# A change to a kernel

A Trainium2 kernel in Tile. Each change is traced through the code before it is run; then its result is given, and at the end why.

## The inputs

From the reference program:

~~~python
D_MODEL = 2048
BATCH = 1
SEQ = 256
DEPTH = 1
HEAD_DIM = 128
DIFF_HEADS = D_MODEL // 512
DIFF_V_DIM = 2 * HEAD_DIM
FOX_HEADS = D_MODEL // 256
Q_BLOCK = 128
ROPE_THETA = 10000.0
N_GROUPS = 4
EXPERTS_PER_GROUP = 8
N_EXPERTS = N_GROUPS * EXPERTS_PER_GROUP
TOP_K = 2
EXPERT_FF = D_MODEL // 4
MOE_BLOCK = 128
LN_EPS = 1e-5
DEEPNORM_ALPHA = (2 * DEPTH) ** 0.25
DEEPNORM_BETA = (8 * DEPTH) ** -0.25
DIFF_QK_COLS = DIFF_HEADS * 2 * HEAD_DIM
DIFF_V_COLS = DIFF_HEADS * DIFF_V_DIM
FOX_QK_COLS = FOX_HEADS * HEAD_DIM
FOX_V_COLS = FOX_HEADS * HEAD_DIM
GATE_COLS = 2 * D_MODEL
IN_SIZES = (DIFF_QK_COLS, DIFF_QK_COLS, DIFF_V_COLS, FOX_QK_COLS, FOX_QK_COLS, FOX_V_COLS, FOX_HEADS, GATE_COLS)
IN_COLS = sum(IN_SIZES)
IN_SPLITS = tuple(np.cumsum(IN_SIZES)[:-1].tolist())
VALUE_SEGMENTS = (2, 5)
kernel_name = "hybrid_diffattn_fox_hmoe_deepnorm"
~~~

The reference program's inputs, by name, type and shape:

~~~text
x: float32 [1, 256, 2048]
w_in: float32 [1, 2048, 10248]
b_forget: float32 [1, 8]
lam_q1: float32 [1, 128]
lam_k1: float32 [1, 128]
lam_q2: float32 [1, 128]
lam_k2: float32 [1, 128]
diff_norm_g: float32 [1, 4, 256]
w_proj_diff: float32 [1, 1024, 2048]
w_proj_fox: float32 [1, 1024, 2048]
w_out: float32 [1, 2048, 2048]
ln1_g: float32 [1, 2048]
ln1_b: float32 [1, 2048]
w_router_group: float32 [1, 2048, 4]
b_router_group: float32 [1, 4]
w_router_expert: float32 [1, 4, 2048, 8]
b_router_expert: float32 [1, 4, 8]
w_gate: float32 [1, 32, 2048, 512]
w_up: float32 [1, 32, 2048, 512]
w_down: float32 [1, 32, 512, 2048]
ln2_g: float32 [1, 2048]
ln2_b: float32 [1, 2048]
~~~

## The kernel

This version passes the check below. Parts that the changes do not touch are left out, as marked.

~~~python
import math
from collections import deque
from contextlib import ExitStack
import numpy as np
import concourse.bacc as bacc
import concourse.bass as bass
import concourse.tile as tile
from concourse import mybir
from concourse.bass_utils import run_bass_kernel_spmd
F32 = mybir.dt.float32
F32R = mybir.dt.float32r
BF = mybir.dt.bfloat16
I32 = mybir.dt.int32
AF = mybir.ActivationFunctionType
ALU = mybir.AluOpType
AX = mybir.AxisListType
PSUM = bass.MemoryType.PSUM
P = 128
S = 256
D = 2048
KD = D // P
HD = 128
IN_COLS = 10248
NE = 32
FF = 512
CAP = 64
MAXOV = 7
EPS = 1e-5
# ... lines 29 to 41 stand in the diff
    i = np.arange(P)
    c[:, C_ID:C_ID + P] = np.eye(P)
    c[:, C_TRI:C_TRI + P] = i[:, None] <= i[None, :]
    c[:, C_ONE:C_ONE + P] = 1.0
    c[:, C_IO1:C_IO1 + CAP] = 1 + np.arange(CAP)
# ... lines 47 to 52 stand in the diff
    ang = np.arange(S, dtype=np.float32)[:, None] * inv.astype(np.float32)[None, :]
    cos, sin = np.cos(ang).astype(np.float32), np.sin(ang).astype(np.float32)
    for t in range(2):
        q = slice(t * P, t * P + P)
        r[:, R_COS + t * P:R_COS + t * P + P] = np.concatenate([cos[q], cos[q]], 1)
        r[:, R_SIN + t * P:R_SIN + t * P + P] = np.concatenate([-sin[q], sin[q]], 1)
    return c, r
def bcast(ap, n):
    return bass.AP(tensor=ap.tensor, offset=ap.offset, ap=[[0, P], [1, n]])
class Fill:
    def __init__(self, width, apart):
        self.now, self.wait, self.live, self.width, self.apart, self.age = deque(), deque(), [], width, apart, 0
    def urgent(self, gen):
        self.now.append(gen)
    def add(self, gen):
        self.wait.append(gen)
# ... lines 69 to 75 left out
    def step_now(self):
        if self.now and not self._step(self.now[0]):
            self.now.popleft()
    def step_tasks(self):
        self.age += 1
        if self.wait and (not self.live or len(self.live) < self.width and self.age >= self.apart):
            self.live.append(self.wait.popleft())
            self.age = 0
        self.live = [g for g in self.live if self._step(g)]
# ... lines 85 to 95 left out
            self.step()
class Layer:
# ... lines 98 to 104 stand in the diff
        return self.small(*args, pool=self.tmpx, **kw)
    def rsqrt(self, v):
        self.nc.gpsimd.tensor_tensor(v, v, self.mhalf[:, :v.shape[-1]], op=ALU.pow)
        return v
    def stream(self, segs, lead, first):
# ... lines 110 to 119 stand in the diff
                else:
                    for j, m in ((0, 1), (1, 1), (2, 2)):
# ... lines 122 to 124 left out
        def split(t, src, n):
            nc.scalar.activation(t[:, 0, :, :n], src, AF.Copy)
            nc.vector.tensor_sub(t[:, 1, :, :n], src, t[:, 0, :, :n].bitcast(F32))
        def prep(h):
            i, j = divmod(h, 2)
# ... lines 130 to 136 stand in the diff
                        s["ahead"](k0 + 2 * j)
                    split(t, raws[i][:, 2 * j:2 * j + 2, :n], n)
                else:
                    for k in (0, 1) if j == 0 else (None,):
                        c = slice(0, 2) if k is None else slice(k, k + 1)
# ... lines 142 to 147 left out
        for i, (s, k0) in enumerate(plist):
            n, K = s["n"], s["K"]
            if k0 == 0:
                if s.get("before"):
                    s["before"]()
                s["ps"] = [self.pj.tile([P, 512], F32, name="pj", tag="pj", bufs=4) for _ in range(2)]
            if s.get("need"):
                s["need"](k0)
            for j in range(2):
                h = 2 * i + j
# ... lines 158 to 165 stand in the diff
                mm = nc.tensor.matmul
                ks = [(kk, k0 + 2 * j + kk, *s["lhs"](k0 + 2 * j + kk), slice(tt * P, tt * P + P), s["ps"][tt][:, :n]) for tt in range(2) for kk in range(2)]
# ... lines 168 to 184 left out
                if s.get("after"):
# ... lines 186 to 189 left out
            raws.pop(i)
    def load_x(self, k, m):
        (self.nc.sync if k > 3 else self.nc.scalar).dma_start(self.xn[k // 8][:, k % 8:k % 8 + m], self.a["xT"][:, k:k + m])
    def split_x(self, k, m=2):
        nc = self.nc
        c = slice(k % 8, k % 8 + m)
        x, h = self.xn[k // 8][:, c], self.xTh[k // 8][:, c]
        nc.scalar.activation(h, x, AF.Copy)
        nc.vector.tensor_sub(self.xTl[k // 8][:, c], x, h.bitcast(F32))
    def warm(self, n):
        o = self.at()
        for _ in range(n):
            self.nc.tensor.matmul(o[:, :2 * P], self.zero[:, :P], self.zero, start=True, stop=True)
    def x_lhs(self, k):
        return self.xTh[k // 8][:, k % 8], self.xTl[k // 8][:, k % 8]
    def at(self):
        return self.ps.tile([P, 512], F32, name="at", tag="at", bufs=3)
    def heads_task(self, rows, dst, h0, scale):
        nc = self.nc
        tr = None
        for t in range(3):
            if tr is not None:
                nc.scalar.activation(dst[:, h0:h0 + 4, (t - 1) * P:t * P], tr.rearrange("p (h d) -> p h d", h=4), AF.Copy, scale=scale)
            if t < 2:
                tr = self.at()
                for j in range(4):
                    nc.tensor.transpose(tr[:, j * P:(j + 1) * P], rows[t][:, j], self.ident)
                yield
    def rope_task(self, ps, dst, c, scale):
        nc = self.nc
        rot = []
        for t in range(2):
# ... lines 222 to 227 left out
            nc.vector.tensor_tensor(a, v, cos[:, None, :].to_broadcast([P, 4, HD]), op=ALU.mult)
# ... lines 229 to 234 left out
    def plain_task(self, ps, dst, c, scale):
        nc = self.nc
        rows = []
# ... lines 238 to 266 left out
    def diff_task(self, h, t):
# ... lines 268 to 292 left out
        of = self.att([P, S], "of", bufs=2)
        ss = self.att([P, 1], "ss", bufs=2)
        v = self.att([P, 1], "rv", bufs=2)
        nc.scalar.activation(of, o, AF.Square, accum_out=ss)
# ... lines 297 to 408 left out
    def mix_task(self, ps, n, which):
# ... lines 410 to 419 left out
        if which == 1:
            tr = None
            for t in range(3):
                yield
                if tr is not None:
                    k = 4 * n % 8
                    v = tr.rearrange("p (k q) -> p k q", k=4)
                    hi = self.mTh[n // 2][:, k:k + 4, (t - 1) * P:t * P]
                    nc.scalar.activation(hi, v, AF.Copy)
                    nc.vector.tensor_sub(self.mTl[n // 2][:, k:k + 4, (t - 1) * P:t * P], v, hi.bitcast(F32))
# ... lines 430 to 433 left out
    def router_prep(self):
# ... lines 435 to 437 left out
        for i in range(2):
            for j in (1, 0):
                m = self.small([P, 8, 36], "dg", bufs=1)
                nc.vector.tensor_tensor(m, w[:, 8 * i:8 * i + 8], b[:, j, 8 * i:8 * i + 8, None].to_broadcast([P, 8, 36]), op=ALU.mult)
                nc.vector.tensor_reduce(s[:, i, j], m.rearrange("p k e -> p e k"), axis=AX.X, op=ALU.add)
# ... lines 443 to 452 left out
    def load_xr(self, n):
        self.xr[n] = []
        for t in range(2):
            xr = self.small([P, 512], "sg", bufs=4)
            self.nc.sync.dma_start(xr, self.a["x"][0][t * P:(t + 1) * P, n * 512:(n + 1) * 512])
            self.xr[n].append(xr)
    def resid_task(self, ps, n):
# ... lines 460 to 462 left out
        for t in range(2):
            yield
            nc.vector.scalar_tensor_tensor(r[t], r[t], ALPHA, ps[t], op0=ALU.mult, op1=ALU.add)
# ... lines 466 to 476 left out
        for t in range(2):
            for k in range(4 * n, 4 * n + 4):
                nc.tensor.matmul(self.lg[:, t], rT[:, t, k % 4], self.gw[:, k], start=k + t == 0, stop=k + t == KD)
        for t in range(2 if n < 3 else 0):
            nc.scalar.activation(self.r_quarter(t, n), r[t].rearrange("p (c k) -> p k c", k=4), AF.Copy)
        if n < 2:
            self.load_xr(n + 2)
# ... lines 484 to 500 stand in the diff
        self.lam = self.small([P, 1], "lam", bufs=1)
        self.lamv = self.small([P, 4], "lamin", bufs=1)
        self.lnT = self.small([P, 2, KD], "lnT", bufs=1)
# ... lines 504 to 508 left out
        def lead(i):
            if i in (1, 2, 3):
                self.load_x(4 * i, 4)
            if i == 5:
                nc.sync.dma_start(self.rope, a["rope"])
                nc.sync.dma_start(self.cst, a["consts"])
            if i == 9:
                nc.sync.dma_start(self.dg, bcast(a["diff_norm_g"][0], 1024))
                nc.sync.dma_start(self.bf, bcast(a["b_forget"][0], 8))
# ... lines 518 to 523 left out
        def seg(w, n, K, lhs, done, **kw):
            segs.append(dict(w=w, n=n, K=K, lhs=lhs, done=done, **kw))
        def x_after(k):
            if k == KD - 2:
                nc.vector.tensor_copy(self.identb, self.ident)
                nc.vector.tensor_copy(self.maskb, self.rope[:, R_MASK:R_MASK + P])
        for c in range(2):
            seg(w5[c], 512, KD, self.x_lhs, lambda ps, c=c: fill.urgent(self.rope_task(ps, self.dq, c, SCALE)), ahead=self.split_x if c == 0 else None, after=x_after if c == 1 else None)
        for c in range(2):
            seg(w5[2 + c], 512, KD, self.x_lhs, lambda ps, c=c: fill.urgent(self.rope_task(ps, self.dk, c, 1.0)))
        for c in range(2):
# ... lines 535 to 543 stand in the diff
                for h in range(4):
                    for t in range(2):
# ... lines 546 to 550 left out
        for c in range(2):
            seg(w5[6 + c], 512, KD, self.x_lhs, lambda ps, c=c: fq_done(ps, c), before=start_fox if c == 0 else None)
        for c in range(2):
            seg(w5[8 + c], 512, KD, self.x_lhs, lambda ps, c=c: fill.urgent(self.plain_task(ps, self.fk, c, 1.0)))
        for c in range(3):
# ... lines 556 to 579 stand in the diff
            seg(w5[10 + n], 512, KD, self.x_lhs, lambda ps, n=n: fill.urgent(self.gate_task(ps, n, 0)))
            seg(wpd[n], 512, 8, lambda k: (self.ofh[:, k], self.ofl[:, k]),
                lambda ps, n=n: fill.urgent(self.mix_task(ps, n, 0)), before=start_u if n == 0 else None)
        for n in range(4):
            seg(w5[14 + n], 512, KD, self.x_lhs, lambda ps, n=n: fill.urgent(self.gate_task(ps, n, 1)), extra=ahead)
# ... lines 585 to 600 stand in the diff
                need=o_need if n == 0 else None, extra=o_extra)
        self.stream(segs, lead, first)
# ... lines 603 to 610 stand in the diff
    @staticmethod
    def late(e):
        if e < NE // 2 or e == NE - 1:
            return e - 3 if e % 2 and e > 1 else None
# ... lines 615 to 626 stand in the diff
                return
            src = next(self.src, None)
# ... lines 629 to 640 stand in the diff
        self.free.extend(self.used)
        self.used.clear()
# ... lines 643 to 652 stand in the diff
        self.norm = keep.tile([P, 2, 2], F32, name="norm")
        self.nbs = keep.tile([P, 2], F32, name="nbs")
# ... lines 655 to 662 left out
        L = self.small([P, 2, 36], "L", bufs=1)
        for t in range(2):
            nc.vector.scalar_tensor_tensor(L[:, t], self.gsum, nmu[:, t:t + 1], self.lg[:, t], op0=ALU.mult, op1=ALU.add)
        self.io1 = self.cst[:, C_IO1:C_IO1 + CAP]
        for t in range(2):
            nc.vector.scalar_tensor_tensor(L[:, t], L[:, t], rstd[:, t:t + 1], self.bsum, op0=ALU.mult, op1=ALU.add)
        self.q1 = keep.tile([P, 2, NE], F32, name="q1")
# ... lines 670 to 672 left out
    def norm_rows(self, t, n):
        nc = self.nc
        k = slice(4 * n, 4 * n + 4)
# ... lines 676 to 678 left out
        else:
            nc.scalar.activation(r, r, AF.Identity, scale=s, bias=b)
            nc.scalar.activation(self.rh[t][:, k], r, AF.Copy)
    def low_rows(self, t, n):
        k = slice(4 * n, 4 * n + 4)
        self.nc.vector.tensor_sub(self.rl[t][:, k], self.r_quarter(t, n), self.rh[t][:, k].bitcast(F32))
    def routing(self, L):
        nc, keep, small = self.nc, self.keep, self.small
# ... lines 687 to 691 left out
        nc.vector.tensor_reduce(gmax, L[:, :, 0:4], axis=AX.X, op=ALU.max)
        for t in range(2):
            nc.vector.scalar_tensor_tensor(r[:, t], L[:, t, 0:4], gmax[:, t:t + 1], self.cst[:, C_REV4:C_REV4 + 4], op0=ALU.is_equal, op1=ALU.mult)
        nc.vector.tensor_reduce(f, r, axis=AX.X, op=ALU.max)
        for t in range(2):
            nc.vector.tensor_scalar(pen[:, t], r[:, t], f[:, t:t + 1], -3.0e38, op0=ALU.is_lt, op1=ALU.mult)
        nc.vector.tensor_tensor(sel, L[:, :, 4:36].rearrange("p t (g e) -> p t g e", g=4), pen[:, :, :, None].to_broadcast([P, 2, 4, 8]), op=ALU.add)
        sel = sel.rearrange("p t g e -> p t (g e)")
        v = small([P, 2, 8], "v", bufs=1)
        key = small([P, 2, NE], "key", bufs=1)
        top = small([P, 2, 8], "top", bufs=1)
        M = small([P, 2, NE], "M", BF, bufs=1)
        E = [keep.tile([P, 2, NE], F32, name=f"E{i}") for i in range(2)]
        for t in range(2):
            nc.vector.max(v[:, t], sel[:, t])
        for t in range(2):
            nc.vector.scalar_tensor_tensor(key[:, t], sel[:, t], v[:, t, 1:2], self.cst[:, C_REV:C_REV + NE], op0=ALU.is_ge, op1=ALU.mult)
# ... lines 709 to 733 left out
    def choice_weights(self):
        nc, keep = self.nc, self.keep
# ... lines 736 to 741 left out
        nc.vector.tensor_reduce(gs, self.eg, axis=AX.X, op=ALU.add)
# ... lines 743 to 758 left out
    def gather(self, oh, xs, k, m=2, both=False):
# ... lines 760 to 774 left out
        at = self.flip = 1 - self.flip
# ... lines 776 to 806 left out
    def up(self, lhs, piece, release, hooks=()):
# ... lines 808 to 823 left out
    def room(self, name, shape):
# ... lines 825 to 838 left out
    def down(self, hs, piece, release, pT, cols, after=lambda i, t, c: None, first=False, inside=()):
        nc = self.nc
        def add(i, c, t, yh, yl):
# ... lines 842 to 844 left out
            a = self.acc[t][:, c]
# ... lines 846 to 849 left out
            self.after.append(lambda: after(i, t, c))
        for i, c in enumerate(cols):
# ... lines 852 to 855 left out
            else:
                w = [piece() for _ in hs]
            Y = self.ps.tile([P, 512], F32, name="Y", tag="Y", bufs=2)[:, :n]
            for k in range(4):
                for f in dict(inside).get((i, k), ()):
# ... lines 861 to 863 left out
                for j in range(2):
                    nc.tensor.matmul(Y[j * CAP:(j + 1) * CAP], hs[j % len(hs)][:, k], w[j % len(hs)][:, k * n:(k + 1) * n], start=k == 0, stop=k == 3)
# ... lines 866 to 870 left out
            for t in range(2):
                self.pend.append(lambda i=i, c=c, t=t, y=y: add(i, c, t, y[:, 0], y[:, 1]))
    def flush(self, n=1):
        for _ in range(n):
            if self.pend:
                self.pend.popleft()()
    def flush_after(self):
        while self.after:
            self.after.popleft()()
    def row(self, i):
        o = self.pt()
        self.nc.tensor.matmul(o, self.ident[:16, i:i + 1].to_broadcast([16, P]), self.rows, start=True, stop=True)
        return o
    def residual(self, n):
        nc = self.nc
        g, b = self.row(n), self.row(4 + n)
        for t in range(2):
            k = slice(4 * n, 4 * n + 4)
            v = self.work[:, t * 512:t * 512 + 512]
            a = self.acc[t][:, n * 512:(n + 1) * 512]
            nc.vector.tensor_tensor(v.rearrange("p (c k) -> p k c", k=4), self.rh[t][:, k].bitcast(F32), self.rl[t][:, k].bitcast(F32), op=ALU.add)
# ... lines 892 to 894 left out
    def moe(self):
        nc = self.nc
        self.slot, self.todo, self.after = {}, deque(), deque()
        pop = self.free.popleft
        groups = [(e, 4) for e in range(0, NE, 4)]
        nxt, rel = self.next_piece, self.release
# ... lines 901 to 917 stand in the diff
            for n in (2, 3):
# ... lines 919 to 931 stand in the diff
                for k in range(0, KD - 4, 2):
                    hooks[k + (k == 0)].append(lambda k=k, oh=oh, xs=xs: self.gather(oh, xs, k + 4, both=k > 0))
                hooks[1].append(later)
# ... lines 935 to 937 left out
                hooks[12].append(lambda: self.todo.extend(weights()))
            else:
                hooks[2].append(lambda: self.flush(2))
                for k in (1, 3, 4):
                    hooks[k].append(lambda: self.todo and self.todo.popleft()())
                hooks[6].append(lambda e=e - 1, Gs=Gs: h.__setitem__(e % 3, self.act(Gs, f"h{e % 3}", self.slot[e][0])))
            if last:
                m = groups[g + 1]
                noh = self.places(*m)
                nxs = new_xs()
# ... lines 948 to 961 stand in the diff
            if last:
                for k in range(8, KD, 2):
                    self.gather(noh, nxs, k)
                self.todo.extend(self.spread(noh, *m))
                g, xs = g + 1, nxs
            f = self.late(e)
            if f is not None:
                inside = {(0, 2): [lambda Gs=Gs: h.__setitem__(f % 3, self.act(Gs, "wr1", self.slot[NE - 1][0]))]} if e == NE - 1 else {}
                hs = [h[f % 3], h[(f + 1) % 3]]
                self.down(hs, nxt, rel, self.slot[f][1], QUARTERS, first=f == 0, inside=inside)
            if e == 28:
                self.ln2_rows()
        self.tail([h[(NE - 2) % 3], h[(NE - 1) % 3]])
    def overflow_tables(self):
        nc, keep, small = self.nc, self.keep, self.small
        c = self.pt()
        for t in range(2):
            for i, E in enumerate((self.E0, self.E1)):
                nc.tensor.matmul(c[:NE, 0:1], E[:, t], self.ones[:, 0:1], start=t + i == 0, stop=t + i == 2)
        n = small([NE, 1], "ovn", bufs=1)
        nb = small([NE, 1], "ovb", bufs=1)
        nc.vector.tensor_copy(n, c[:NE, 0:1])
        nc.vector.tensor_scalar(nb, n, float(CAP), None, op0=ALU.is_gt)
        for i in (2, 3):
            nc.vector.scalar_tensor_tensor(nb, n, float(CAP * i), nb, op0=ALU.is_gt, op1=ALU.add)
        c = self.pt()[:, :2 * NE].rearrange("p (t e) -> p t e", t=2)
        nbb = nb[:, 0:1].to_broadcast([NE, P])
        nc.tensor.matmul(c[:, 0], nbb, self.cst[:NE, C_TRI:C_TRI + NE], start=True, stop=True)
        nc.tensor.matmul(c[:, 1], nbb, self.cst[:NE, C_ID:C_ID + NE], start=True, stop=True)
        room = self.room("Gs", [P, 512])
        end, q, m = (room[:, 64 * i:64 * i + 64].rearrange("p (t e) -> p t e", t=2) for i in range(3))
        base = room[:, 192:192 + NE]
        cmp = room[0:1, 256:512].rearrange("p (i e) -> p i e", i=8)
        nc.vector.tensor_copy(end, c)
        nc.vector.tensor_tensor(base, end[:, 0], end[:, 1], op=ALU.subtract)
        nc.vector.scalar_tensor_tensor(q, base[:, None, :].to_broadcast([P, 2, NE]), float(CAP), self.q1, op0=ALU.mult, op1=ALU.add)
        nc.vector.tensor_scalar(q, q, float(CAP), None, op0=ALU.subtract)
        nc.vector.scalar_tensor_tensor(q, self.q1, float(CAP), q, op0=ALU.is_gt, op1=ALU.mult)
        self.ov = keep.tile([P, 2, 2], F32, name="ov")
        for s, E in enumerate((self.E0, self.E1)):
            nc.vector.tensor_tensor(m, E, q, op=ALU.mult)
            nc.vector.tensor_reduce(self.ov[:, s], m, axis=AX.X, op=ALU.add)
# ... lines 1004 to 1033 stand in the diff
            p0 = self.room("sil", [P, 2, 2 * CAP]).rearrange("p s (t c) -> p s t c", t=2)
            nc.vector.memset(pv, 0.0)
            for t in range(2):
                for s in range(2):
                    nc.vector.tensor_scalar(p0[:, s, t], self.io1, self.ov[:, s, t:t + 1], None, op0=ALU.is_equal)
                    nc.vector.scalar_tensor_tensor(pv[:, t, 0], p0[:, s, t], self.w[:, s, t:t + 1], pv[:, t, 0], op0=ALU.mult, op1=ALU.add)
                nc.vector.tensor_tensor(oh[:, t, 0], p0[:, 0, t], p0[:, 1, t], op=ALU.add)
# ... lines 1041 to 1047 stand in the diff
            self.weigh(pv, wr)
            pT = self.turned(oh, 0, 2)
            Gs = self.up(lambda k: xs[:, k, :CAP], lambda: next(src), lambda: None)
            h = self.act(Gs, "h0", wr[:, :CAP])
            self.down([h], lambda: next(src), lambda: None, pT[:, 0], QUARTERS)
            self.flush(2)
            for t in range(2):
                for i, c in enumerate(LAST):
                    nc.vector.bn_stats(self.stats[:, t, i], self.acc[t][:, c])
# ... lines 1057 to 1070 stand in the diff
            self.flush()
            self.flush_after()
        self.ln2()
        self.overflow()
    def ln2(self):
# ... lines 1076 to 1086 left out
        turned = self.res[1].rearrange("p (k q) -> p k q", k=8)
        x = self.res[2].rearrange("p (t c) -> p t c", t=2)
        for n in range(2):
            c = slice(n * 512, n * 512 + 512)
            for t in range(2):
                nc.scalar.activation(x[:, t, c], self.acc[t][:, c], AF.Identity, scale=rstd[:, t:t + 1], bias=nbs[:, t:t + 1])
# ... lines 1093 to 1101 left out
        for n in range(2):
            for t in range(2):
                r = self.res[0][:, n * 1024 + t * 512:n * 1024 + (t + 1) * 512]
                nc.vector.scalar_tensor_tensor(r, self.acc[t][:, 1024 + n * 512:1536 + n * 512], nmu[:, t:t + 1], self.gb2[:, 0, n], op0=ALU.add, op1=ALU.mult)
                nc.vector.scalar_tensor_tensor(r, r, rstd[:, t:t + 1], self.gb2[:, 1, n], op0=ALU.mult, op1=ALU.add)
        for n in range(2):
            for t in range(2):
                nc.sync.dma_start(self.out["out"][t * P:(t + 1) * P, n * 512:(n + 1) * 512], self.res[0][:, n * 1024 + t * 512:n * 1024 + (t + 1) * 512])
            for k in (4 * n, 4 * n + 2):
                nc.sync.dma_start(self.out["outT"][:, k:k + 2], turned[:, k:k + 2])
def build(nc, tc, a, out, stop=None):
    L = Layer(nc, tc, a, out, stop)
    with ExitStack() as ctx:
        L.pool = lambda name, ctx=ctx, **kw: ctx.enter_context(tc.tile_pool(name=name, bufs=1, reuse_waits="tile", **kw))
        L.keep, L.big = L.pool("keep"), L.pool("big")
        ctx.enter_context(tc.manual_schedule())
        L.src, L.wq, L.free, L.used, L.pf, L.spare, L.turn, L.scratch, L.flip, L.pend = L.order(), deque(), deque(), deque(), 0, 0, 0, None, 0, deque()
        L.cst = L.keep.tile([P, C_ALL], F32, name="cst")
        L.mhalf = L.keep.tile([P, 2], F32, name="mhalf")
        nc.vector.memset(L.mhalf, -0.5)
        L.scratr = L.keep.tile([P, 1536], F32R, name="scratr")
        L.dram = L.pool("dram", ctx, space=bass.MemoryType.DRAM)
        L.lnK = L.keep.tile([P, 2, KD], F32, name="lnK")
        L.lnP = L.keep.tile([P, 2, KD], F32, name="lnP")
        with ExitStack() as first:
            L.tmp = L.pool("tmpa", first, side="right")
            L.pj, L.ps = L.pool("psp", first, space=PSUM), L.pool("psa", first, space=PSUM)
# ... lines 1129 to 1138 stand in the diff
            L.trib = L.tmp.tile([P, 2 * P], BF, name="trib")
            L.lg = L.ps.tile([P, 2, 36], F32, name="lg")
            L.rope = L.tmpx.tile([P, R_ALL], F32, name="rope")
            L.zero = L.tmp.tile([P, 2 * P], BF, name="zero")
            L.identb = L.tmpx.tile([P, P], BF, name="identb")
            L.maskb = L.tmpx.tile([P, P], BF, name="maskb")
# ... lines 1145 to 1165 stand in the diff
    a["w_in3"] = packed(w_in[:, 5120:6152], 344)
# ... lines 1167 to 1174 stand in the diff
    a["ln1_kp"] = np.ascontiguousarray(gb.reshape(2, KD, P).transpose(2, 0, 1))
    a["ln2_kp"] = np.ascontiguousarray(np.stack([f("ln2_g")[0], f("ln2_b")[0]]).reshape(2, KD, P).transpose(2, 0, 1))
    a["ln1_pk"] = np.ascontiguousarray(gb.reshape(2, 4, P, 4).transpose(2, 0, 1, 3).reshape(P, 2, KD))
    return a
def kernel(**inputs):
    arrays = inputs_of(inputs)
    nc = bacc.Bacc("TRN2", target_bir_lowering=False, num_devices=1, dynamic_dma_scratch_size=1024)
    a = {n: nc.dram_tensor(n, v.shape, mybir.dt.from_np(v.dtype), kind="ExternalInput").ap() for n, v in arrays.items()}
    out = {n: nc.dram_tensor(n, v, F32, kind="ExternalOutput").ap() for n, v in (("out", (S, D // 2)), ("outT", (P, 8, S)))}
    with tile.TileContext(nc) as tc:
        build(nc, tc, a, out)
    res = run_bass_kernel_spmd(nc, [arrays], core_ids=[0])
    first = res.results[0]["outT"].transpose(2, 1, 0).reshape(S, D // 2)
    return np.concatenate([first, res.results[0]["out"]], 1).reshape(1, S, D)
~~~

## The check

Each version is built for the chip and then run in the instruction-level simulator with its race detector on. The run must end, and the outputs must be finite and agree with the reference within bounds. A version can fail by a data race, a semaphore race, a deadlock, NaN or inf, wrong values, a read of memory that it has not written, or a refusal by the build. The simulator fills memory that was never written with NaN and refuses most reads of bytes that still belong to an earlier tile. Tile gives a tile its slot at its first write; tiles of one tag take their slots in the order in which the code first writes them, while other ready work may be reordered; a deadlock over slots is found when the kernel is built. The race detector takes semaphore waits and drains, with what follows from them, as order. Queue order serves between TensorE's matmuls and transposes, except in the row-tile case below; on another engine it does not order a compute instruction's write after an earlier compute instruction's read, whatever the distance. It also counts as data races, when nothing orders them, two engines on one PSUM bank and 32-partition quadrant, reads included; two matmuls from different row tiles of one tiling mode into one bank and quadrant; and two Pool instructions in which different Q7 cores both read or both write the same 16 partitions, the cores being counted from each operand's start partition. A wait on an engine's compute instruction covers its earlier compute instructions. Most reads of SBUF or PSUM bytes last written under another tensor's name are refused, padding included.

## Change 1, to the kernel above

~~~diff
--- before.py
+++ after.py
@@ -29,13 +29,13 @@
 QUARTERS = [slice(0, 512), slice(512, 1024), slice(1024, 1536), slice(1536, 2048)]
 LAST = [slice(0, 256), slice(256, 768), slice(768, 1280), slice(1280, 1792), slice(1792, 2048)]
 SCRATCH = {"Gs": 0, "sil": 0, "w1e": 1024, "st": 256, "h0": 512, "h1": 768, "h2": 1024, "wr0": 1280, "wr1": 1536}
-EXTRA = ("ex0", "ex1", "ex2", "ex3", "ex4")
+EXTRA = ("ex0", "ex1", "ex2")
 ALPHA = 2.0 ** 0.25
 LAM_INIT = 0.8 - 0.6 * math.exp(-0.3 * 0)
 SCALE = HD ** -0.5
 NEG = -1.0e30
 C_ID, C_TRI, C_ONE, C_IO1 = 0, 128, 256, 384
-C_REV4, C_REV, C_IO8, C_ALL = 448, 452, 484, 492
+C_REV4, C_REV, C_IO8, C_INC, C_ALL = 448, 452, 484, 492, 524
 R_COS, R_SIN, R_MASK, R_ALL = 0, 256, 512, 640
 def shape_constants():
     c = np.zeros((P, C_ALL), np.float32)
@@ -47,6 +47,7 @@
     c[:, C_REV4:C_REV4 + 4] = 4 - np.arange(4)
     c[:, C_REV:C_REV + NE] = (NE - np.arange(NE)) / 64
     c[:, C_IO8:C_IO8 + 8] = np.arange(8)
+    c[:, C_INC:C_INC + NE] = np.where(np.arange(NE) % 2, 1023, 1)
     r = np.zeros((P, R_ALL), np.float32)
     r[:, R_MASK:R_MASK + P] = np.where(i[None, :] <= i[:, None], 0.0, NEG)
     inv = np.float32(10000.0) ** (-np.arange(0, HD, 2, dtype=np.float32) / np.float32(HD))
@@ -98,7 +99,10 @@
     def __init__(self, nc, tc, a, out, stop=None):
         self.nc, self.tc, self.a, self.out, self.stop = nc, tc, a, out, stop
     def big_tile(self, tag, shape, dtype, name=None):
-        return (self.last if tag in EXTRA[3:] else self.extra if tag in EXTRA else self.big).tile(shape, dtype, tag=tag, name=name or tag, bufs=1)
+        return (self.exw if tag == "exw" else self.last if tag == EXTRA[1] else self.extra if tag in EXTRA else self.big).tile(shape, dtype, tag=tag, name=name or tag, bufs=1)
+    def two(self, tag, shape, dtype, name=None):
+        t = self.big_tile(tag, [P, 2, 2048], dtype, name)
+        return [t[:, i] if len(shape) == 1 else t[:, i].rearrange("p (a b) -> p a b", b=shape[1]) for i in range(2)]
     def small(self, shape, name, dtype=F32, bufs=None, pool=None):
         return (pool or self.tmp).tile(shape, dtype, name=name, tag=name, **({"bufs": bufs} if bufs else {}))
     def att(self, *args, **kw):
@@ -110,10 +114,13 @@
         nc = self.nc
         plist = [(s, k0) for s in segs for k0 in range(0, s["K"], 4)]
         raws, hls = {}, {}
+        ww, hl = self.two("ww", [4, 512], F32), self.two("hl", [2048], F32R)
+        raw_room = [ww[1], self.strm.tile([P, 4, 512], F32, name="w1", tag="w1"), ww[0]]
+        hl_room = [v.rearrange("p (a b c) -> p a b c", a=2, b=2) for v in hl] + [self.strm.tile([P, 2, 2, 512], F32R, name="hl2", tag="hl2")]
         def load(i):
             if i < len(plist):
                 s, k0 = plist[i]
-                r = self.big_tile(f"w{i % 3}", [P, 4, 512], F32, name="raw")
+                r = raw_room[i % 3]
                 if i:
                     lead(i)
                     nc.sync.dma_start(r[:, :, :s["n"]], s["w"][k0 // 4])
@@ -130,7 +137,7 @@
             if i < len(plist):
                 s, k0 = plist[i]
                 n = s["n"]
-                t = self.big_tile(f"hl{h % 3}", [P, 2, 2, 512], F32R, name="hl")
+                t = hl_room[h % 3]
                 hls[h] = t
                 if i:
                     if s.get("ahead"):
@@ -158,8 +165,9 @@
                 prep(h + 2)
                 if j == 0:
                     load(i + 3)
-                    if i + 3 >= len(plist):
-                        self.free.append(f"w{i % 3}")
+                    if i + 2 == len(plist):
+                        assert i % 3 == 0
+                        self.free.append("ww")
                     if s.get("extra"):
                         s["extra"]()
                 t = hls.pop(h)
@@ -484,17 +492,15 @@
     def phase_a(self):
         nc, a = self.nc, self.a
         w5, w3 = a["w_in5"], a["w_in3"]
-        B = self.big_tile
+        B = self.two
         self.fill = fill = Fill(2, 5)
         self.sg, self.xr, self.ck = {}, {}, {}
         self.ident = self.cst[:, C_ID:C_ID + P]
         self.ones = self.cst[:, C_ONE:C_ONE + P]
-        self.xn = [B(g, [P, 8, S], F32, name="xn") for g in ("fq", "fk")]
-        self.xTh = [B(f"xTh{i}", [P, 8, S], F32R) for i in range(2)]
-        self.xTl = [B(f"xTl{i}", [P, 8, S], F32R) for i in range(2)]
-        self.dq = B("dq", [P, 8, S], F32)
-        self.dk = B("dk", [P, 8, S], F32)
-        self.dv = B("dv", [P, 2, 1024], F32)
+        self.xn = B("fqk", [8, S], F32, name="xn")
+        self.xTh, self.xTl = B("xTh", [8, S], F32R), B("xTl", [8, S], F32R)
+        self.dq, self.dk = B("dqk", [8, S], F32)
+        self.dv, self.fv = B("dfv", [2, 1024], F32)
         self.dg = self.small([P, 1024], "dg", bufs=1)
         self.bf = self.small([P, 8], "bf", bufs=1)
         self.br = self.small([P, 36], "br", bufs=1)
@@ -535,9 +541,8 @@
             seg(w5[4 + c], 512, KD, self.x_lhs, lambda ps, c=c: fill.urgent(self.v_task(ps, self.dv, c)))
         def start_fox():
             fill.add(self.lam_task())
-            self.fq, self.fk = B("fq", [P, 8, S], F32), B("fk", [P, 8, S], F32)
-            self.fv = B("fv", [P, 2, 1024], F32)
-            self.ofh, self.ofl = B("of0", [P, 8, S], F32R, name="ofh"), B("of1", [P, 8, S], F32R, name="ofl")
+            self.fq, self.fk = B("fqk", [8, S], F32)
+            self.ofh, self.ofl = B("of", [8, S], F32R)
         def fq_done(ps, c):
             fill.urgent(self.plain_task(ps, self.fq, c, SCALE))
             if c == 0:
@@ -556,24 +561,23 @@
             seg(w3[c], 344, KD, self.x_lhs, lambda ps, c=c: fv_done(ps, c))
         def start_u():
             fill.drain_tasks()
-            self.m = [B("dq", [P, D], F32, name="m0"), B("dk", [P, D], F32, name="m1")]
-            self.foh, self.fol = B("fo0", [P, 8, S], F32R, name="foh"), B("fo1", [P, 8, S], F32R, name="fol")
+            self.m = B("dqk", [D], F32, name="m")
+            self.foh, self.fol = B("fo", [8, S], F32R)
             for g in range(4):
                 for t in range(2):
                     fill.add(self.fox_task(g, t))
         def start_f():
             fill.drain_tasks()
-            self.mTh = [B("fq", [P, 8, S], F32R, name="mTh"), B("fk", [P, 8, S], F32R, name="mTh")]
-            self.mTl = [B("dv", [P, 8, S], F32R, name="mTl"), B("fv", [P, 8, S], F32R, name="mTl")]
+            self.mTh, self.mTl = B("fqk", [8, S], F32R, name="mTh"), B("dfv", [8, S], F32R, name="mTl")
             self.gw = self.small([P, KD, 36], "gw", bufs=1)
             nc.sync.dma_start(self.gw, a["w_r"])
             fill.add(self.router_prep())
             nc.gpsimd.tensor_copy(self.trib, self.cst[:, C_TRI:C_TRI + S])
             self.swap_pools()
-            self.free.extend(EXTRA[:3])
+            self.free.append(EXTRA[0])
         def ahead():
             self.pf += 1
-            if self.pf % 2 == 0:
+            if self.pf % 4 == 0:
                 self.load_expert(1)
         wpd, wpf, wo = a["w_proj_diff"], a["w_proj_fox"], a["w_out"]
         for n in range(4):
@@ -585,16 +589,22 @@
             seg(wpf[n], 512, 8, lambda k: (self.foh[:, k], self.fol[:, k]),
                 lambda ps, n=n: fill.urgent(self.mix_task(ps, n, 1)), before=start_f if n == 0 else None, extra=ahead)
         def start_o():
-            self.r = [B(g, [P, 2, KD // 2, P], F32, name="r") for g in ("of0", "of1")]
-            self.free.extend(("xTl0", "xTl1", "xTh0", "xTh1"))
+            self.r = [v.rearrange("p (t k) q -> p t k q", t=2) for v in B("of", [KD, P], F32, name="r")]
+            self.free.extend(("xTl", "xTh"))
+            self.work = self.big_tile(EXTRA[2], [P, D], F32, name="work")
+            self.rows = self.work[:16, 1024:1536]
+            nc.sync.dma_start(self.rows, a["ln_rows"])
+            nc.gpsimd.tensor_scalar(self.rows[:8], self.rows[:8], ALPHA, None, op0=ALU.mult)
         def o_need(k0):
             if k0 == 12:
                 fill.drain()
-                self.free.extend(("dq", "dk", "fo0", "fo1"))
+                self.free.extend(("dqk", "fo"))
                 self.load_xr(0)
                 self.load_xr(1)
         def o_extra():
-            self.load_expert(1)
+            self.pf += 1
+            if self.pf % 2 == 0:
+                self.load_expert(1)
         for n in range(4):
             seg(wo[n], 512, KD, lambda k: (self.mTh[k // 8][:, k % 8], self.mTl[k // 8][:, k % 8]),
                 lambda ps, n=n: fill.urgent(self.resid_task(ps, n)), before=start_o if n == 0 else None,
@@ -603,8 +613,8 @@
         fill.drain()
     def order(self):
         for e in range(NE):
-            for j in range(8):
-                yield self.a["w_up" if j % 2 else "w_gate"][0, e].rearrange("(j p k) c -> j p k c", p=P, k=4)[j // 2]
+            for j in range(4):
+                yield self.a["w_gu"][e, j]
             if self.late(e) is not None:
                 yield from self.order_down(self.late(e))
         yield from self.order_down(NE - 2)
@@ -615,12 +625,13 @@
         return e - 2 if e % 2 == 0 and e < NE - 2 else None
     def order_down(self, e):
         if e == NE - 2:
-            for i in range(8):
-                yield self.a["w_down_end"][i].rearrange("p (k c) -> p k c", c=512)
+            yield self.a["w_down_ends"][0]
+            for i in range(3):
+                yield self.a["w_down_end"][i]
+            yield self.a["w_down_ends"][1]
         else:
             for c in range(4):
-                for i in (e, e + 1):
-                    yield self.a["w_down"][i, c]
+                yield self.a["w_dn"][e // 2, c]
     def load_expert(self, n):
         for _ in range(n):
             if len(self.free) <= self.spare:
@@ -629,12 +640,16 @@
             if src is None:
                 return
             tag = self.free.popleft()
-            t = self.big_tile(tag, [P, 2048], F32, name="we")
-            self.nc.sync.dma_start(t[:, :4 * src.shape[2]].rearrange("p (k c) -> p k c", k=4), src)
-            self.wq.append((t, tag))
+            t = self.big_tile(tag, [P, 4096], F32, name="we")
+            n = src.shape[1]
+            self.nc.sync.dma_start(t[:, :n], src)
+            if n == 4096:
+                self.wq.append((t[:, :2048], None))
+            self.wq.append((t[:, n - 2048:n], tag))
     def next_piece(self):
         t, tag = self.wq.popleft()
-        self.used.append(tag)
+        if tag:
+            self.used.append(tag)
         return t
     def release(self):
         n = len(self.used)
@@ -643,10 +658,10 @@
         self.load_expert(n)
     def ln1(self):
         nc, keep = self.nc, self.keep
-        self.free.append("hl2")
+        self.swap_stream()
+        self.free.append("exw")
         self.load_expert(len(self.free))
-        self.rh = [self.big_tile(g, [P, KD, P], F32R, name="rh") for g in ("fq", "fk")]
-        self.rl = [self.big_tile(g, [P, KD, P], F32R, name="rl") for g in ("dv", "fv")]
+        self.rh, self.rl = self.two("fqk", [KD, P], F32R, name="rh"), self.two("dfv", [KD, P], F32R, name="rl")
         mv = self.small([P, 2, 2], "mv", bufs=1)
         for t in range(2):
             nc.vector.bn_aggr(mv[:, t], self.stats[:, t])
@@ -901,17 +916,16 @@
         self.scratch = self.small([P, 1792], "scratch", bufs=1)
         self.yt = self.small([P, 2, 512], "yt", F32R, bufs=1)
         oh = self.oh
+        room = self.two("hl", [KD // 2, 4 * CAP], F32, name="xs")
         def new_xs():
-            x = [self.big_tile(f"hl{i}", [P, KD // 2, 4 * CAP], F32, name="xs") for i in range(2)]
+            x = room
             return lambda k: x[k // 8][:, k % 8]
         xs = new_xs()
         self.gather(oh, xs, 0, m=1)
         self.gather(oh, xs, 1, m=1)
         for t in range(2):
             self.low_rows(t, 1)
-        self.free.append("of0")
         self.gather(oh, xs, 2)
-        self.load_expert(1)
         for t in range(2):
             self.norm_rows(t, 2)
         def later():
@@ -919,13 +933,13 @@
                 for t in range(2):
                     nc.scalar.activation(self.rh[t][:, 4 * n:4 * n + 4], self.r_quarter(t, n), AF.Copy)
                     self.low_rows(t, n)
-            self.free.append("of1")
+            self.free.append("of")
             self.load_expert(1)
         g, h, Gs = 0, [None] * 3, None
         for e in range(NE):
             e0, n = groups[g]
             j = e % 2
-            self.spare = {2: 2, 5: 1, 28: 1, 31: 3}.get(e, 0)
+            self.spare = {2: 1, 28: 1, 31: 1}.get(e, 0)
             hooks = {k: [] for k in range(KD)}
             last = e == e0 + n - 1 and e < NE - 1
             if e == 0:
@@ -948,14 +962,9 @@
                 for k in range(0, 8, 2):
                     hooks[8 + k].append(lambda k=k, noh=noh, nxs=nxs: self.gather(noh, nxs, k))
             if e == 3:
-                self.acc = [self.big_tile(pop(), [P, D], F32, name="acc") for _ in range(2)]
+                self.acc = self.two(pop(), [D], F32, name="acc")
             if e == 4:
                 hooks[8].append(self.overflow_tables)
-            if e == 6:
-                self.work = self.big_tile(pop(), [P, D], F32, name="work")
-                self.rows = self.work[:16, 1024:1536]
-                nc.sync.dma_start(self.rows, self.a["ln_rows"])
-                nc.gpsimd.tensor_scalar(self.rows[:8], self.rows[:8], ALPHA, None, op0=ALU.mult)
             if e in (9, 10, 13, 14):
                 hooks[8].append(lambda n=(e - 9) // 4 * 2 + (e - 9) % 4: self.residual(n))
             Gs = self.up(lambda k: xs(k)[:, (e - e0) * CAP:(e - e0 + 1) * CAP], nxt, rel, hooks)
@@ -1004,30 +1013,31 @@
         nc.vector.tensor_tensor(cmp, end[0:1, 0, None, :].to_broadcast([1, 8, NE]), self.cst[0:1, C_IO8:C_IO8 + 8, None].to_broadcast([1, 8, NE]), op=ALU.is_le)
         ef = small([1, 8], "ovf", bufs=1)
         nc.vector.tensor_reduce(ef, cmp, axis=AX.X, op=ALU.add)
-        self.ovi = keep.tile([1, 16], I32, name="ovi")
+        self.ovi = keep.tile([1, 24], I32, name="ovi")
         nc.vector.tensor_scalar(self.ovi[:, 0:8], ef, float(NE - 1), None, op0=ALU.min)
         nc.vector.tensor_copy(self.ovi[:, 8:9], end[0:1, 0, NE - 1:NE])
+        nc.vector.tensor_tensor(cmp, cmp, self.cst[0:1, None, C_INC:C_INC + NE].to_broadcast([1, 8, NE]), op=ALU.mult)
+        nc.vector.tensor_reduce(ef, cmp, axis=AX.X, op=ALU.add)
+        nc.vector.tensor_scalar(self.ovi[:, 16:24], ef, 15361.0, None, op0=ALU.min)
     def overflow(self):
         nc, tc = self.nc, self.tc
-        tags = [self.free.popleft() for _ in range(6)]
+        tags = [self.free.popleft() for _ in range(3)]
         n = nc.values_load(self.ovi[0:1, 8:9], min_val=0, max_val=MAXOV)
         with tc.For_i(0, n, 1) as b:
             e = nc.values_load(self.ovi[0:1, bass.ds(b, 1)], min_val=0, max_val=NE - 1, engines=[mybir.EngineType.SP])
+            d = nc.values_load(self.ovi[0:1, bass.ds(b + 16, 1)], min_val=0, max_val=15361, engines=[mybir.EngineType.SP])
             def pieces():
-                i = 0
+                up, down = self.a["w_gu"].rearrange("e j p c -> (e j p) c"), self.a["w_dn"].rearrange("e j p (i c) -> (e j p i) c", i=2)
                 for j in range(4):
-                    for name in ("w_gate", "w_up"):
-                        w = self.a[name][0].rearrange("e d c -> (e d) c")[bass.ds(e * D, D), :].rearrange("(j p k) c -> j p k c", j=4, p=P)[j]
-                        t = self.big_tile(tags[i % 4], [P, 2048], F32, name="we")
-                        i += 1
-                        nc.sync.dma_start(t.rearrange("p (k c) -> p k c", k=4), w)
-                        yield t
+                    t = self.two(tags[j % 2], [2048], F32, name="we")
+                    for i in range(2):
+                        nc.sync.dma_start(t[i], up[bass.ds(e * 512 + j * P, P), i * 2048:i * 2048 + 2048])
+                        yield t[i]
                 for j in range(4):
-                    w = self.a["w_down"].rearrange("e j p k c -> (e j p) k c")[bass.ds(e * 512 + j * P, P)]
-                    t = self.big_tile(tags[i % 4], [P, 2048], F32, name="we")
-                    i += 1
-                    nc.sync.dma_start(t.rearrange("p (k c) -> p k c", k=4), w)
-                    yield t
+                    if j % 2 == 0:
+                        t = self.two(tags[j // 2], [2048], F32, name="we")
+                    nc.sync.dma_start(t[j % 2], down[bass.ds(d + j * 256, P, 2)])
+                    yield t[j % 2]
             src = pieces()
             oh = self.scratr[:, :512].rearrange("p (t a s) -> p t a s", t=2, a=4)[:, :, :2]
             pv = self.small([P, 2, 2, CAP], "pw", bufs=1)
@@ -1041,7 +1051,7 @@
                 nc.vector.tensor_scalar(oh[:, t, 1], p0[:, 0, t], 0.0, None, op0=ALU.mult)
             nc.vector.tensor_scalar(self.ov, self.ov, float(CAP), None, op0=ALU.subtract)
             oh = self.scratr[:, :512].rearrange("p (t s) -> p t s", t=2)[:, :, :P]
-            xs = self.big_tile(tags[5], [P, KD, P], F32, name="xs")
+            xs = self.big_tile(tags[2], [P, KD, P], F32, name="xs")
             for k in range(0, KD, 2):
                 self.gather(oh, lambda k: xs[:, k], k)
             wr = self.room("wr0", [P, 2 * CAP])
@@ -1057,14 +1067,15 @@
             self.ln2()
     def ln2_rows(self):
         nc = self.nc
-        self.gb2 = self.big_tile(self.free.popleft(), [P, 2, 2, 512], F32, name="gb2")
+        t = self.two(self.free.popleft(), [D], F32, name="gb2")
+        self.gb2, self.res = t[0].rearrange("p (i n c) -> p i n c", i=2, n=2), [t[1]]
         for i in range(2):
             for n in range(2):
                 nc.scalar.activation(self.gb2[:, i, n], self.row(10 + 4 * i + n), AF.Copy)
     def tail(self, hs):
         nc = self.nc
         self.stats = self.room("st", [P, 2, len(LAST) * 6]).rearrange("p t (c s) -> p t c s", s=6)
-        self.res = [self.big_tile(self.free.popleft(), [P, D], F32, name="res") for _ in range(3)]
+        self.res += self.two(self.free.popleft(), [D], F32, name="res")
         self.spare = 0
         self.down(hs, self.next_piece, self.release, self.slot[NE - 1][1], LAST, lambda i, t, c: nc.vector.bn_stats(self.stats[:, t, i], self.acc[t][:, c]))
         for _ in range(2):
@@ -1129,10 +1140,16 @@
             with ExitStack() as att:
                 L.tmpx = L.pool("tmpx", att)
                 after = att.pop_all()
+            with ExitStack() as st:
+                L.strm = L.pool("strm", st, side="right")
+                behind = st.pop_all()
+            def swap_stream():
+                behind.close()
+                L.exw = L.pool("exw", ctx)
             def swap_pools():
                 after.close()
                 L.extra = L.pool("extra", ctx)
-            L.swap_pools = swap_pools
+            L.swap_pools, L.swap_stream = swap_pools, swap_stream
             L.gsum = L.tmp.tile([P, 36], F32, name="gsum")
             L.bsum = L.tmp.tile([P, 36], F32, name="bsum")
             L.stats = L.tmp.tile([P, 2, 4, 6], F32, name="stats")
@@ -1145,21 +1162,22 @@
             L.phase_a()
             L.ln1()
         L.last = L.pool("last", ctx)
-        L.free.extend(EXTRA[3:])
-        L.load_expert(2)
+        L.free.append(EXTRA[1])
+        L.load_expert(1)
         L.tmp, L.ps = L.pool("tmpm", side="right"), L.pool("psm", space=PSUM)
         L.moe()
 def packed(w, n):
     return np.ascontiguousarray(w.reshape(-1, 4, P, w.shape[1] // n, n).transpose(3, 0, 2, 1, 4))
 def inputs_of(inputs):
     f = lambda n: np.ascontiguousarray(np.asarray(inputs[n]))
-    a = {n: f(n) for n in ("x", "b_forget", "diff_norm_g", "w_proj_diff", "w_proj_fox", "w_out", "w_gate", "w_up", "w_down")}
+    a = {n: f(n) for n in ("x", "b_forget", "diff_norm_g", "w_proj_diff", "w_proj_fox", "w_out")}
     a["consts"], a["rope"] = shape_constants()
     we = f("w_router_expert")[0].transpose(1, 0, 2).reshape(D, 32)
     wr = np.concatenate([f("w_router_group")[0], we], 1)
     a["w_r"] = np.ascontiguousarray(wr.reshape(KD, P, 36).transpose(1, 0, 2))
     a["b_r"] = np.concatenate([f("b_router_group")[0], f("b_router_expert")[0].reshape(32)])
-    a["w_down"] = np.ascontiguousarray(a["w_down"][0].reshape(NE, 4, P, 4, 512).transpose(0, 3, 2, 1, 4))
+    a["w_gu"] = np.stack([f(n)[0].reshape(NE, 4, P, 2048) for n in ("w_gate", "w_up")], 3).reshape(NE, 4, P, 4096)
+    a["w_dn"] = np.ascontiguousarray(f("w_down")[0].reshape(NE // 2, 2, 4, P, 4, 512).transpose(0, 4, 3, 1, 2, 5)).reshape(NE // 2, 4, P, 4096)
     a["xT"] = np.ascontiguousarray(a["x"][0].T.reshape(KD, P, S).transpose(1, 0, 2))
     w_in = f("w_in")[0]
     a["w_in5"] = packed(np.concatenate([w_in[:, :5120], w_in[:, 6152:]], 1), 512)
@@ -1167,8 +1185,8 @@
     for n in ("w_proj_diff", "w_proj_fox", "w_out"):
         a[n] = packed(a[n][0], 512)
     end = f("w_down")[0, NE - 2:].reshape(2, 4, P, D).transpose(2, 0, 1, 3)
-    cols = lambda i, c: np.ascontiguousarray(end[:, i, :, c]).reshape(P, -1)
-    a["w_down_end"] = np.stack([cols(slice(0, 2), c) if c.stop - c.start == 256 else cols(slice(i, i + 1), c) for c in LAST for i in range(1 if c.stop - c.start == 256 else 2)], 0)
+    cols = lambda c: np.ascontiguousarray(end[..., c]).reshape(P, -1)
+    a["w_down_ends"], a["w_down_end"] = (np.stack([cols(c) for c in LAST if c.stop - c.start == n], 0) for n in (256, 512))
     a["lam_v"] = np.ascontiguousarray(np.stack([f(n)[0] for n in ("lam_q1", "lam_k1", "lam_q2", "lam_k2")], 1))
     a["ln_rows"] = np.concatenate([f(n)[0].reshape(4, 512) for n in ("ln1_g", "ln1_b", "ln2_g", "ln2_b")], 0)
     gb = np.stack([f("ln1_g")[0], f("ln1_b")[0]])
~~~

### Trace

1. Hunks in order.
- Constants: `EXTRA` shrinks to three tags; `cst` grows to 524 columns with `C_INC` (1, 1023 alternating).
- `big_tile` routes "exw", "ex1", "ex0"/"ex2" to pools `exw`, `last`, `extra`; `two` cuts one [P, 2, 2048] tile into halves.
- `stream`: raw and hl rings become fixed rooms (`ww`, `w1`, `hl`, `hl2`); "ww" is freed at `i + 2 == len(plist)`.
- `phase_a`, `start_fox`, `start_u`, `start_f`, `start_o`: pairs merge into tags fqk, xTh, xTl, dqk, dfv, of, fo; `work` and `rows` move to `start_o` under "ex2"; prefetch rates halve.
- `order`, `order_down`, `load_expert`, `next_piece`: loads of 4096 columns, two pieces per tag.
- `ln1`: `swap_stream`, "exw".
- `moe`: one `xs` room on "hl", new `spare`, `acc` from one tag.
- `overflow_tables`, `overflow`: index `d`, three tags.
- `ln2_rows`, `tail`: `gb2` and `res` from two tags.
- `build`, `inputs_of`: pool `strm`; arrays `w_gu`, `w_dn`, `w_down_ends`.

2. The assert. Each segment gives K/4 entries. K=16: rope 4, dv 2, fq 2, fk 2, fv 3, gates 8, `wo` 4, so 25 segments and 100 entries. K=8: 8 segments, 16 entries. The length is 116, the test fires at i=114, and 114 % 3 = 0 holds.

3. Is "ww" freed too early? `raw_room = [ww[1], w1, ww[0]]`. Piece 113 uses index 2 (`ww[0]`), 114 uses `ww[1]`, 115 uses `w1`. At i=114, j=0, `prep(h + 2)` prepares h=230, which is piece 115. The halves of piece 114 (h=228, 229) were prepared during i=113. No read of `ww` is traced after `self.free.append("ww")`, so a following `load_expert` may retake the tag.

4. Fixed rooms: `load(i + 3)` at (i, 0) overwrites room i % 3. Its last reader is `prep(2i+1)`, traced at (i-1, 1). `prep(h + 2)` writes `hl_room[(h+2) % 3]`, the room of h-1, whose matmuls were traced one step earlier, while h and h+1 hold the other two. These are write-after-read pairs inside one live tile, ordered by Tile from the access history. The shape is 2·2·512 = 2048 per half.

5. Tag reuse in phase A. `xn` (fqk) is last read by `split_x` in segment 0, before `start_fox` makes `fq, fk`. `dv, fv` now share one tile created early; `fv` is written in the `w3` segments, and the tile is retaken as `mTl` after `fill.drain_tasks()` in `start_f`. `r` as "p (t k) q" with t=2 gives [P, 2, 8, P], the old shape. In `moe`, `self.free.append("of")` stands after the last `low_rows` in `later`, so both halves of `r` are read before the tag is retaken.

6. `work` on "ex2": pool `extra` exists from `swap_pools` in `start_f`, before `start_o`. The DMA writes `rows` [16, 512]; the Pool `tensor_scalar` works in place on partitions 0 to 7, one Q7 core, SBUF only. `residual` writes columns 0 to 1023 and leaves 1024 to 1535 alone. "ex2" never enters `free`.

7. Pools. Right side: `tmpa` opens, then `strm`; `strm` closes in `ln1`, before `first` closes, which is last-in first-out. Left side: `tmpx` closes before `extra`, then `exw` and `last` follow. Big tags before: 20 in `big` at 8 KiB, 3 in `extra`, 2 in `last`, 200 KiB. After: `big` holds ww, hl, fqk, xTh, xTl, dqk, dfv, of, fo, 9 × 16 = 144 KiB; `strm` 16, replaced by `exw` 16; `extra` 16 + 8; `last` 16; again 200 KiB. Phase A holds 160 KiB both ways. Growth is 128 bytes in `cst` and 32 in `ovi`; the remaining tiles are in lines left out, so no byte total can be formed.

8. Slot count at the start. `ahead` fires once per entry: 16 gate entries, 8 `wpf` entries. "ex0" is freed before the first `wpf` entry, and one load follows at pf=20. `o_extra` runs 16 times from pf=25, giving 8 attempts at even pf, that is at odd entries. Tags: xTl, xTh at entry 0, dqk, fo at entry 3, ww at entry 14 (i=114). Loads happen at entries 1, 3, 5, 7 and 15. With "exw" in `ln1` and "ex1" in `build`, 8 double tiles are loaded at the start of `moe`, and "of" makes 9. An expert's `up` takes 4 double tiles, and a `down` pair takes 4.

9. Spares. `release` loads `len(self.used)` times unless `len(free) <= spare`. At e=2 one tag is held, and `pop()` at e=3 takes it for `acc`: 8 rotate. At e=28 one is held, and `ln2_rows` takes it: 7 rotate. At e=31, `late(31)` = 28, so `up(31)` (4), `down(28)` (4) and the tail (5 loads) remain in the source. With spare 1 the first release keeps one tag, and each later release reloads one while the source still has loads; `tail` finds a tag for `res`, 6 rotate. A gate half carries tag None, so a tag is released only once its second half is taken; the placement of `release` in `up` is left out. After the tail all 6 return to `free`, and `overflow` needs 3.

10. Piece order. `w_gu[e, j]` is gate then up, rows j·512 + 4p + k, matching "(j p k) c". `w_dn` reshaped (pair, i, k, p, c, col) and transposed to (pair, c, p, i, k, col) gives expert 2·pair then 2·pair+1. Is f even? `late` returns e-3 for odd e and e-2 for even e, both even. The tail: `w_down_ends[0]` has 2·4·256 = 2048 columns, one piece with its tag at `t[:, 0:2048]`; the three middle ones have 4096, two pieces; this gives 1+2+2+2+1 = 8 pieces as before.

11. The `xs` room. Gathers for the next group write chunk k at hook 8+k (k ≤ 6) and chunks 8 to 15 after `up`; those chunks were read by then. The room is created after `stream` ends, so the "hl" tile is finished.

12. Index `d`. `down` rows are e2·1024 + j·256 + 2p + i. `cmp` is 1 for experts 0 to e-1, since `end` is cumulative. The weighted sum is 512·e for even e and 512·(e-1) + 1 for odd e, which is (e//2)·1024 + e%2. For e=31 it is 15361. With all 32 set it is 16384, clamped to 15361. The last row is 15361 + 768 + 254 = 16383 of 16384. If the bound is taken as start + 256, it reaches 16385; how `bass.ds(..., P, 2)` treats its third argument and bound is not printed, and the Trainium skill does not say. `ovi[16 + b]` with b ≤ 6 is written; columns 9 to 15 are never read. The operands are SBUF, partition 0, on VectorE.

13. Loop tags. j=0 uses tags[0], j=1 tags[1], j=2 tags[0] again: the new tile waits for the matmuls on pieces 0 and 1, which are traced before because pieces come from `next(src)` on demand in k order; the body of `up` is left out. `down` takes one piece per column block, two per tile. `xs` sits on tags[2] apart.

14. No fault follows from the printed lines. Possible faults rank as: a build refusal over the stepped dynamic slice, an extra register or space, then a slot cycle in the unprinted `up`. The riskiest new access is `down[bass.ds(d + j * 256, P, 2)]`, kept in range by the clamp `15361.0` with `op0=ALU.min`. The version is forecast to pass.

Verdict before the run: it passes the check (chance of passing: 62 in 100).

### Result

The version passed the check. It also gave the right result on a Trainium2 chip.

## Why change 1 passed

A near version deadlocked:

~~~text
DeadlockException: Deadlock detected!
Tile pw_5255 (needed by I-5256, InstTensorTensor from kernel.py::794) is waiting for a slot of tag 'pw' (without tag= or offset=, a tile's tag is its name) of pool 'tmpm' (bufs=1); all of that tag's slots are held by pw_5170.
Tile xs_5030 (needed by I-5070, InstActivation from kernel.py::786) is waiting for a slot of tag 'hl' of pool 'big' (bufs=1); all of that tag's slots are held by xs_4751.
Tile o_5108 (needed by I-5109, InstMatmult from kernel.py::780) is waiting for a slot of tag 'o' (without tag= or offset=, a tile's tag is its name) of pool 'psm' (bufs=3); all of that tag's slots are held by o_5061, o_5076, o_5093.
[cut]
~~~

From that version to this one (the hunks that bear on the fault; 4 others are left out):

~~~diff
--- before.py
+++ after.py
@@ -916,6 +917,7 @@
         self.yt = self.small([P, 2, 512], "yt", F32R, bufs=1)
         oh = self.oh
+        room = self.two("hl", [KD // 2, 4 * CAP], F32, name="xs")
         def new_xs():
-            x = self.two("hl", [KD // 2, 4 * CAP], F32, name="xs")
+            x = room
             return lambda k: x[k // 8][:, k % 8]
         xs = new_xs()
~~~

The tightest place is `xs` in `moe`. The next group's gathers start inside the last expert's `up`, at `hooks[8 + k]` for k = 0, 2, 4, 6, while that `up` still has chunks 8 to 15 of the current `xs` to read.

The kernel before the change was protected by two tags, `f"hl{i}"`: chunks 0 to 7 had been read by hook 8, and chunks 8 to 15 were gathered only after `up`.

The near version makes one new tile per group on tag "hl", `bufs=1`. The rule, from the check and the message: a tile takes its slot at its first write and waits until the holder is finished. The message shows xs_5030, needed by I-5070, waiting on xs_4751, and matmul I-5109 waiting for an `o` slot with all three held. The cycle likely closes because the remaining `up` matmuls stand behind I-5109 in the written order, which `tc.manual_schedule()` in `build` keeps on each engine. The bodies of `up` and `gather` are not printed.

Here `room = self.two("hl", ...)` is made once and `new_xs` sets `x = room`. No slot is requested per group: the gather of chunks k and k+1 follows only their earlier reads, traced before hook 8+k.

The trace in hindsight. Step 11 decided it: each chunk of the one `room` is read before it is rewritten. It did not say that a fresh tile on "hl" would deadlock, and step 14 ranked the `bass.ds` slice as the riskiest access instead.

Step 8 is false in "one load follows at pf=20": `seg(wpf[n], ...)` stands in the same loop as `seg(w5[14 + n], ...)`, so gate and `wpf` entries alternate by 4 and 2, `start_f` frees "ex0" before pf=5, and the load follows at pf=8. The count of 8 tiles stands.

Step 9 is false in "remain in the source": of those 13 loads up to 7 are already issued, one per rotating tag, leaving at least 6.

Steps 9, 11 and 13 rested on the unprinted `up`; step 6 partly on unprinted lines of `residual`.

The result settles the build doubts: stepped slice, extra register, space, slot cycle. It does not show whether the `overflow` loop took a trip on these inputs.

To carry over. When two single-slot tags are merged into one, check each new tile of the merged tag: where its first write is traced before the last read of either half of the previous tile, that read must not depend on the write or stand behind work that waits for it.
